# A change to a kernel

A Trainium2 kernel in Tile. Each change is traced through the code before it is run; then its result is given, and at the end why.

## The reference

~~~python
import numpy as np
def setup_inputs():
    batch, dim = 1024, 4096
    return {
        "x": np.random.randn(batch, dim).astype(np.float32),
        "y": np.random.randn(batch, dim).astype(np.float32),
        "axis": -1,
    }
def reference(x: np.ndarray, y: np.ndarray, axis: int) -> np.ndarray:
    return np.sum(np.abs(x - y), axis=axis).astype(np.float32)
import numpy as _np_drawn
_drawn = setup_inputs
def setup_inputs():
    _np_drawn.random.seed(254050287)
    return _drawn()
~~~

## The kernel

This version passes the check below.

~~~python
from contextlib import ExitStack
import concourse.bass as bass
import concourse.tile as tile
from concourse import mybir
from concourse._compat import with_exitstack
F32 = mybir.dt.float32
ABS = mybir.ActivationFunctionType.Abs
AX = mybir.AxisListType.X
F32 = mybir.dt.float32
ABS = mybir.ActivationFunctionType.Abs
AX = mybir.AxisListType.X
PIECES = [1728, 1024, 640, 384, 320]
HALVES = [2048, 2048]
class Entry:
    def __init__(self, nc):
        self.nc = nc
        self.rest = []
        hook = nc.inst_callbacks[-1]
        here = nc.cur_bb.bb.name
        done = []
        def closing(ins):
            if done or nc.cur_bb.bb.name == here or ins.engine != mybir.EngineType.Pool:
                return
            mine = [x.opcode for x in nc.cur_bb.bb.instructions if x.engine == mybir.EngineType.SP]
            if mine.count("EventSemaphore") < 2:
                return
            done.append(ins)
            for x in self.rest:
                nc.cur_bb.bb.instructions.append(x)
        nc.remove_inst_callback(hook)
        nc.push_inst_callback(closing)
        nc.push_inst_callback(hook)
    def put(self, emit, before=None):
        nc = self.nc
        hook = nc.inst_callbacks[-1]
        lower = nc._always_lower_symbolic_ap
        nc.remove_inst_callback(hook)
        nc._always_lower_symbolic_ap = False
        n = len(nc.cur_bb.bb.instructions)
        try:
            emit()
        finally:
            nc._always_lower_symbolic_ap = lower
            nc.push_inst_callback(hook)
        here = nc.cur_bb.bb.instructions
        main = nc.main_func.blocks[0].instructions
        while len(here) > n:
            mine = here.pop(n)
            if before is None:
                self.rest.append(mine)
            else:
                first = next(i for i, x in enumerate(main) if x.engine == mine.engine and x.opcode == before)
                main.insert(first, mine)
@with_exitstack
def kernel_body(ctx, tc, x, y, axis, out):
    nc = tc.nc
    P = nc.NUM_PARTITIONS
    R, C = x.shape
    K = R // P
    xr = x.rearrange("(p k) c -> p k c", p=P, k=K)
    yr = y.rearrange("(p k) c -> p k c", p=P, k=K)
    orr = out.rearrange("(p k) -> p k", p=P, k=K)
    assert sum(PIECES) == C and sum(HALVES) == C
    n_part = len(PIECES) - 1
    n2 = len(HALVES)
    H = K // 2
    entry = Entry(nc)
    put = entry.put
    def sbuf(name, shape):
        return nc.alloc_sbuf_tensor(name, shape, F32, align_bytes=256).ap()
    xa = sbuf("xa_rows", [P, H, C])
    xb = sbuf("xb_rows", [P, H, C])
    yb = sbuf("yb_rows", [P, H, C])
    ro = sbuf("ro_sums", [P, K])
    half = sbuf("half_sums", [P, 2, n2])
    absd = nc.alloc_psum_tensor("abs_piece", [P, C], F32).ap()
    last = sbuf("last_piece", [P, n_part + PIECES[-1]])
    s_first = nc.alloc_semaphore("s_first")
    s_xb = nc.alloc_semaphore("s_xb")
    s_row = [nc.alloc_semaphore(f"s_row{k}") for k in range(H - 1)]
    s_piece = [nc.alloc_semaphore(f"s_piece{i}") for i in range(len(PIECES))]
    s_sub = nc.alloc_semaphore("s_sub")
    s_act = nc.alloc_semaphore("s_act")
    s_end = nc.alloc_semaphore("s_end")
    s_out = nc.alloc_semaphore("s_out")
    for r in (slice(0, 1), slice(1, H)):
        put(lambda: nc.sync.dma_start(out=xa[:, r, :], in_=xr[:, r, :]).then_inc(s_first, 16), before="Drain")
    put(lambda: nc.scalar.dma_start(out=yb, in_=yr[:, 0:H, :]).then_inc(s_first, 16), before="UnconditionalBranch")
    put(lambda: nc.sync.dma_start(out=xb[:, 0:H - 1, :], in_=xr[:, H:K - 1, :]).then_inc(s_xb, 16))
    for k in range(H - 1):
        put(lambda: nc.sync.wait_ge(s_sub, k + 1))
        put(lambda: nc.sync.dma_start(out=yb[:, k, :], in_=yr[:, H + k, :]).then_inc(s_row[k], 16))
    o = 0
    for i, w in enumerate(PIECES):
        c = slice(o, o + w)
        put(lambda: nc.sync.dma_start(out=xb[:, H - 1, c], in_=xr[:, K - 1, c]).then_inc(s_piece[i], 16))
        if i == 0:
            put(lambda: nc.sync.wait_ge(s_sub, H))
        put(lambda: nc.sync.dma_start(out=yb[:, H - 1, c], in_=yr[:, K - 1, c]).then_inc(s_piece[i], 16))
        o += w
    count = [0, 0]
    def sub(tx, ty, waits):
        for s, v in waits:
            put(lambda: nc.vector.wait_ge(s, v))
        put(lambda: nc.vector.tensor_sub(out=tx, in0=tx, in1=ty).then_inc(s_sub, 1))
        count[0] += 1
    def take_back(waits):
        for s, v in waits:
            put(lambda: nc.vector.wait_ge(s, v).then_inc(s, -v))
    def absum(tx, to, sem, out=None):
        put(lambda: nc.scalar.wait_ge(s_sub, count[0]))
        put(lambda: nc.scalar.activation(tx if out is None else out, tx, ABS, accum_out=to).then_inc(sem, 1))
        count[1] += sem is s_act
    for k in range(H):
        sub(xa[:, k, :], yb[:, k, :], [(s_first, 48)] if k == 0 else [])
        absum(xa[:, k, :], ro[:, k:k + 1], s_act)
    take_back([(s_first, 48)])
    sub(xb[:, 0, :], yb[:, 0, :], [(s_xb, 16), (s_row[0], 16)])
    absum(xb[:, 0, :], ro[:, H:H + 1], s_act)
    take_back([(s_xb, 16), (s_row[0], 16)])
    for k in (1, 2):
        o = 0
        for i, w in enumerate(HALVES):
            c = slice(o, o + w)
            sub(xb[:, k, c], yb[:, k, c], [(s_row[k], 16)] if i == 0 else [])
            absum(xb[:, k, c], half[:, k - 1, i:i + 1], s_act)
            o += w
        take_back([(s_row[k], 16)])
    done56 = count[1]
    o = 0
    for i, w in enumerate(PIECES):
        c = slice(o, o + w)
        tx, ty = xb[:, H - 1, c], yb[:, H - 1, c]
        if i == 2:
            put(lambda: nc.vector.wait_ge(s_act, done56))
            put(lambda: nc.vector.reduce_sum(out=ro[:, K - 3:K - 1], in_=half, axis=AX).then_inc(s_end, 1))
        if i < n_part:
            sub(tx, ty, [(s_piece[i], 32)])
            absum(tx, last[:, i:i + 1], s_end, absd[:, c])
        else:
            put(lambda: nc.vector.wait_ge(s_piece[i], 32))
            put(lambda: nc.vector.tensor_sub(out=last[:, n_part:n_part + w], in0=tx, in1=ty).then_inc(s_end, 1))
            put(lambda: nc.vector.wait_ge(s_end, n_part + 2))
            put(lambda: nc.vector.reduce_sum(out=ro[:, K - 1:K], in_=last, axis=AX, apply_absolute_value=True).then_inc(s_end, 1))
        o += w
    take_back([(s, 32) for s in s_piece] + [(s_act, done56), (s_sub, count[0])])
    done = n_part + 3
    put(lambda: nc.sync.wait_ge(s_end, done))
    put(lambda: nc.sync.dma_start(out=orr, in_=ro).then_inc(s_out, 16))
    put(lambda: nc.sync.wait_ge(s_end, done).then_inc(s_end, -done))
    put(lambda: nc.sync.wait_ge(s_out, 16).then_inc(s_out, -16))
_INS = ['x', 'y', 'axis']
_OUTS = [((1024,), 'float32')]
_NUMBERS = {'axis': -1}
def kernel(**inputs):
    import numpy as _np
    import concourse.bacc as _bacc
    import concourse.tile as _tile
    from concourse import mybir as _mybir
    from concourse.bass_utils import run_bass_kernel_spmd as _run
    nc = _bacc.Bacc("TRN2", target_bir_lowering=False, num_devices=1)
    arrays, args = {}, []
    for name in _INS:
        if name in _NUMBERS:
            args.append(_NUMBERS[name])
            continue
        a = _np.ascontiguousarray(inputs[name])
        if a.dtype.kind in "iu":
            a = a.astype(_np.int64)
        arrays[f"in_{name}_dram"] = a
        args.append(nc.dram_tensor(f"in_{name}_dram", a.shape, _mybir.dt.from_np(a.dtype), kind="ExternalInput").ap())
    for i, (shape, dtype) in enumerate(_OUTS):
        dt = _mybir.dt.from_np(_np.dtype(dtype))
        args.append(nc.dram_tensor(f"out_{i}_dram", shape, dt, kind="ExternalOutput").ap())
    with _tile.TileContext(nc) as tc:
        kernel_body(tc, *args)
    r = _run(nc, [arrays], core_ids=[0])
    got = tuple(r.results[0][f"out_{i}_dram"] for i in range(len(_OUTS)))
    return got[0]
~~~

## The check

Each version is built for the chip and then run in the instruction-level simulator with its race detector on. The run must end, and the outputs must be finite and agree with the reference within bounds. A version can fail by a data race, a semaphore race, a deadlock, NaN or inf, wrong values, a read of memory that it has not written, or a refusal by the build. The simulator fills memory that was never written with NaN and refuses most reads of bytes that still belong to an earlier tile. Tile gives a tile its slot at its first write; tiles of one tag take their slots in the order in which the code first writes them, while other ready work may be reordered; a deadlock over slots is found when the kernel is built.

## Change 1, to the kernel above

~~~diff
--- before.py
+++ after.py
@@ -9,7 +9,8 @@
 F32 = mybir.dt.float32
 ABS = mybir.ActivationFunctionType.Abs
 AX = mybir.AxisListType.X
-PIECES = [1728, 1024, 640, 384, 320]
+FRONT = 320
+PIECES = [1664, 1024, 640, 320, 128]
 HALVES = [2048, 2048]
 class Entry:
     def __init__(self, nc):
@@ -25,8 +26,15 @@
             if mine.count("EventSemaphore") < 2:
                 return
             done.append(ins)
+            end = nc.cur_bb.bb.instructions
             for x in self.rest:
-                nc.cur_bb.bb.instructions.append(x)
+                if x.engine != mybir.EngineType.Pool:
+                    end.append(x)
+            late = [x for x in self.rest if x.engine == mybir.EngineType.Pool]
+            def at_end(_):
+                while late:
+                    end.append(late.pop(0))
+            nc.at_finalize(at_end)
         nc.remove_inst_callback(hook)
         nc.push_inst_callback(closing)
         nc.push_inst_callback(hook)
@@ -60,7 +68,7 @@
     xr = x.rearrange("(p k) c -> p k c", p=P, k=K)
     yr = y.rearrange("(p k) c -> p k c", p=P, k=K)
     orr = out.rearrange("(p k) -> p k", p=P, k=K)
-    assert sum(PIECES) == C and sum(HALVES) == C
+    assert FRONT + sum(PIECES) == C and sum(HALVES) == C
     n_part = len(PIECES) - 1
     n2 = len(HALVES)
     H = K // 2
@@ -74,7 +82,8 @@
     ro = sbuf("ro_sums", [P, K])
     half = sbuf("half_sums", [P, 2, n2])
     absd = nc.alloc_psum_tensor("abs_piece", [P, C], F32).ap()
-    last = sbuf("last_piece", [P, n_part + PIECES[-1]])
+    last = sbuf("last_piece", [P, n_part + FRONT + PIECES[-1]])
+    front = last[:, n_part:n_part + FRONT]
     s_first = nc.alloc_semaphore("s_first")
     s_xb = nc.alloc_semaphore("s_xb")
     s_row = [nc.alloc_semaphore(f"s_row{k}") for k in range(H - 1)]
@@ -83,14 +92,19 @@
     s_act = nc.alloc_semaphore("s_act")
     s_end = nc.alloc_semaphore("s_end")
     s_out = nc.alloc_semaphore("s_out")
+    s_neg = nc.alloc_semaphore("s_neg")
+    s_front = nc.alloc_semaphore("s_front")
+    s_pool = nc.alloc_semaphore("s_pool")
     for r in (slice(0, 1), slice(1, H)):
         put(lambda: nc.sync.dma_start(out=xa[:, r, :], in_=xr[:, r, :]).then_inc(s_first, 16), before="Drain")
     put(lambda: nc.scalar.dma_start(out=yb, in_=yr[:, 0:H, :]).then_inc(s_first, 16), before="UnconditionalBranch")
-    put(lambda: nc.sync.dma_start(out=xb[:, 0:H - 1, :], in_=xr[:, H:K - 1, :]).then_inc(s_xb, 16))
+    n46 = (H - 1) * C + FRONT
+    xflat, xbflat = x.rearrange("(p k) c -> p (k c)", p=P, k=K), xb.rearrange("p k c -> p (k c)")
+    put(lambda: nc.sync.dma_start(out=xbflat[:, 0:n46], in_=xflat[:, H * C:H * C + n46]).then_inc(s_xb, 16))
     for k in range(H - 1):
         put(lambda: nc.sync.wait_ge(s_sub, k + 1))
         put(lambda: nc.sync.dma_start(out=yb[:, k, :], in_=yr[:, H + k, :]).then_inc(s_row[k], 16))
-    o = 0
+    o = FRONT
     for i, w in enumerate(PIECES):
         c = slice(o, o + w)
         put(lambda: nc.sync.dma_start(out=xb[:, H - 1, c], in_=xr[:, K - 1, c]).then_inc(s_piece[i], 16))
@@ -117,7 +131,7 @@
     take_back([(s_first, 48)])
     sub(xb[:, 0, :], yb[:, 0, :], [(s_xb, 16), (s_row[0], 16)])
     absum(xb[:, 0, :], ro[:, H:H + 1], s_act)
-    take_back([(s_xb, 16), (s_row[0], 16)])
+    take_back([(s_row[0], 16)])
     for k in (1, 2):
         o = 0
         for i, w in enumerate(HALVES):
@@ -127,7 +141,12 @@
             o += w
         take_back([(s_row[k], 16)])
     done56 = count[1]
-    o = 0
+    put(lambda: nc.gpsimd.wait_ge(s_xb, 16))
+    put(lambda: nc.gpsimd.tensor_scalar(out=front, in0=xb[:, H - 1, 0:FRONT], scalar1=-1.0, scalar2=None, op0=mybir.AluOpType.mult).then_inc(s_neg, 1))
+    put(lambda: nc.gpsimd.wait_ge(s_neg, 1).then_inc(s_neg, -1))
+    put(lambda: nc.gpsimd.wait_ge(s_piece[0], 32))
+    put(lambda: nc.gpsimd.dma_start(out=front, in_=yr[:, K - 1, 0:FRONT], accum_op=mybir.AluOpType.add).then_inc(s_front, 16))
+    o = FRONT
     for i, w in enumerate(PIECES):
         c = slice(o, o + w)
         tx, ty = xb[:, H - 1, c], yb[:, H - 1, c]
@@ -139,11 +158,15 @@
             absum(tx, last[:, i:i + 1], s_end, absd[:, c])
         else:
             put(lambda: nc.vector.wait_ge(s_piece[i], 32))
-            put(lambda: nc.vector.tensor_sub(out=last[:, n_part:n_part + w], in0=tx, in1=ty).then_inc(s_end, 1))
+            put(lambda: nc.vector.tensor_sub(out=last[:, n_part + FRONT:], in0=tx, in1=ty).then_inc(s_end, 1))
+            put(lambda: nc.vector.wait_ge(s_front, 16))
             put(lambda: nc.vector.wait_ge(s_end, n_part + 2))
             put(lambda: nc.vector.reduce_sum(out=ro[:, K - 1:K], in_=last, axis=AX, apply_absolute_value=True).then_inc(s_end, 1))
         o += w
-    take_back([(s, 32) for s in s_piece] + [(s_act, done56), (s_sub, count[0])])
+    take_back([(s, 32) for s in s_piece] + [(s_xb, 16), (s_act, done56), (s_sub, count[0])])
+    put(lambda: nc.vector.sem_inc(s_pool, 1))
+    put(lambda: nc.gpsimd.wait_ge(s_pool, 1).then_inc(s_pool, -1))
+    put(lambda: nc.gpsimd.inc_swdge_sem([s_front], [16], mode="sub"))
     done = n_part + 3
     put(lambda: nc.sync.wait_ge(s_end, done))
     put(lambda: nc.sync.dma_start(out=orr, in_=ro).then_inc(s_out, 16))
~~~

### Trace

1. Hunks in order.
 - `FRONT = 320` and a new `PIECES`.
 - `closing` appends non-Pool instructions at once and hands the Pool ones to `nc.at_finalize`.
 - The assert counts `FRONT`.
 - `last` grows to `[P, 4+320+128]`, with `front = last[:, 4:324]`.
 - Three semaphores are added: `s_neg`, `s_front`, `s_pool`.
 - The `xb` load becomes a flat copy of `n46` columns, and the piece loads start at 320.
 - `s_xb` is no longer taken back after row 4.
 - Five Pool instructions are added: wait, `tensor_scalar`, wait, wait, accumulating `dma_start`.
 - The last `tensor_sub` target moves, and a wait on `s_front` is added.
 - The tail takes back `s_xb`, then passes through `s_pool` to a subtraction of 16 from `s_front`.

2. Sizes. 1664+1024+640+320+128 = 3776, and 3776+320 = 4096, so the assert holds. `n_part` is 4. `last` is 452 floats: columns 0..3 for accumulators, 4..323 for `front`, 324..451 for the final difference of width 128. The slice `last[:, n_part + FRONT:]` is 128 wide, which matches `tx` of the last piece (columns 3968..4095). SBUF grows by 512 bytes on a total near 198,900 bytes, below the roughly 208 KiB usable.

3. Flat load. `n46` = 3·4096+320 = 12608. The source is columns 16384..28991 of the flat row. Row 7 starts at 28672, so the last 320 columns are row 7, columns 0..319. The destination `xbflat[:, 0:12608]` is rows 0..2 of `xb` and row 3, columns 0..319. The partition stays in dim 0 and the run is contiguous. Does a piece load overlap it? The first piece writes `xb[:, 3, 320:1984]`, and the last ends at 4096; the ranges are disjoint.

4. Old `xb` content and `yb`. Nothing wrote `xb` earlier. `yb[:, 3, 0:320]` keeps the early row 3 of y and is read only by `sub(xa[:, 3, :], yb[:, 3, :])`, so no later reader meets stale bytes. The piece loads into `yb` row 3 follow `wait_ge(s_sub, H)` on SP, when 4 subtractions have completed; that wait precedes the first such load and SP issues later ones after it.

5. Pool operands. `tensor_scalar` has `in0=xb[:, 3, 0:320]`, an SBUF output `front`, and an immediate of -1. Neither is PSUM. The input is written solely by the flat load; `wait_ge(s_xb, 16)` needs the full 16, and only that DMA increments `s_xb`, so its bytes have landed. No vector subtraction touches columns 0..319 of row 3.

6. Does the accumulate read `front` too early? The Trainium skill's GPSIMD page warns that consecutive Pool instructions do not wait for each other's cores. Here `then_inc(s_neg, 1)` fires at completion and `wait_ge(s_neg, 1).then_inc(s_neg, -1)` stands before the DMA. `front` therefore holds -x in full, and the DMA adds y, giving y - x. Its source is y row 7, columns 0..319, the same columns. The DMA page ties accumulation to the GpSimd queue, which is where this is issued; both sides are fp32, so no cast arises. Destination elements are named once, and no other DMA accesses `front`.

7. Reader of `last`. Vector executes `wait_ge(s_front, 16)`, then `wait_ge(s_end, n_part + 2)`, then the reduction over 452 columns. `s_front` gets its 16 from this DMA alone. `s_end` increments: 1 from the half reduction, 4 from `absum`, 1 from the final subtraction, total 6 = n_part+2. All 452 columns are written by then, and `apply_absolute_value` turns y - x into the needed magnitude. After the reduction `s_end` is 7 = `done`, matching SP's wait.

8. Could Pool and Vector wait for each other? Pool needs `s_xb` 16 and `s_piece[0]` 32. Both come from SP loads gated by `s_sub` values up to 4, which the first four subtractions supply before any Pool dependence. Vector needs Pool only at `s_front`. SP's later loads need nothing from Pool. No cycle.

9. Is the take-back of `s_xb` ordered after Pool's wait? The vector decrement follows the wait on `s_front`, which follows the DMA, which follows Pool's `wait_ge(s_xb, 16)` and `wait_ge(s_piece[0], 32)` in Pool's stream. The same chain covers `s_piece[0]`, now waited on by both engines. Vector's own first wait for `s_xb` is earlier in its stream.

10. Is `s_front` lowered while Vector may still wait? `sem_inc(s_pool, 1)` stands after Vector's wait on `s_front`. Pool waits for `s_pool` 1, takes it back, and only then runs `inc_swdge_sem([s_front], [16], mode="sub")`. The DMA's increments had all arrived for Vector to pass. Nothing waits on `s_front` afterwards, so the value returns to 0.

11. PSUM. `absd[:, c]` now spans columns 320..3967 over the four pieces, within 4096 fp32 = 8 banks. ScalarE alone writes it and no engine reads it; TensorE is idle. Writes are fp32.

12. Placement of Pool code. The list `end` is the block where `closing` fired; Pool's own order is kept by `late.pop(0)`. Other engines' streams are appended as before. Whether a Pool terminator follows in that block, and what `at_finalize` and `inc_swdge_sem` check, is left out of the printed code. The printed lines show Pool's work going after everything Pool still has in that block, and Vector simply waits at `s_front` until then.

13. The half reduction at `i == 2` waits for `s_act` = `done56`, 4+1+4 = 9, unchanged. The tail takes back 9 from `s_act` and the full `count[0]` from `s_sub`: 4+1+4+4 = 13, matching the 13 `sub` calls. Scalar's last wait on `s_sub` precedes its `s_end` increment, which Vector awaited.

14. Weighing. No memory, semaphore or value fault follows from the lines. The riskiest new access is the accumulating DMA into `front`, closed before by the `s_neg` wait and after by `wait_ge(s_front, 16)`. The remaining doubt is in builder behaviour around the late Pool instructions. The forecast is a pass.

Verdict before the run: it passes the check (chance of passing: 80 in 100).

### Result

The version passed the check.

## Why change 1 passed

A near version deadlocked:

~~~text
DeadlockException: Deadlock detected!
simulate(): machine quiescent with 6 timeline(s) still parked — deadlock:
  Core 0: PL waits for SP, SP waits for PL.
  Core 0: PL is stuck at I-113 (TensorScalarPtr, kernel.py:147): s_xb (Sem101) is 0 and must be >= 16. SP I-58 (DMACopy, kernel.py:105) would add 16, but comes 1 instruction after I-177, where SP is stuck.
  Core 0: SP is stuck at I-177 (EventSemaphore, just before kernel.py:105): barrier_Pool_Activation_PE_DVE_SP_release (Sem97) is 0 and must be >= 1. PL I-180 (EventSemaphore, just after kernel.py:150) would add 4, but comes 3 instructions after I-113, where PL is stuck.
[cut]
~~~

From that version to this one (the hunks that bear on the fault; 2 others are left out):

~~~diff
--- before.py
+++ after.py
@@ -21,22 +21,19 @@
         done = []
         def closing(ins):
-            if nc.cur_bb.bb.name == here or ins.engine != mybir.EngineType.Pool:
+            if done or nc.cur_bb.bb.name == here or ins.engine != mybir.EngineType.Pool:
                 return
-            all_ = nc.cur_bb.bb.instructions
-            if done:
-                done.append(ins)
-                if len(done) == 3:
-                    print("IN", ins.name in [x.name for x in all_], ins.opcode)
-                    for x in self.rest:
-                        if x.engine == mybir.EngineType.Pool:
-                            all_.append(x)
-                return
-            mine = [x.opcode for x in all_ if x.engine == mybir.EngineType.SP]
+            mine = [x.opcode for x in nc.cur_bb.bb.instructions if x.engine == mybir.EngineType.SP]
             if mine.count("EventSemaphore") < 2:
                 return
             done.append(ins)
+            end = nc.cur_bb.bb.instructions
             for x in self.rest:
                 if x.engine != mybir.EngineType.Pool:
-                    all_.append(x)
+                    end.append(x)
+            late = [x for x in self.rest if x.engine == mybir.EngineType.Pool]
+            def at_end(_):
+                while late:
+                    end.append(late.pop(0))
+            nc.at_finalize(at_end)
         nc.remove_inst_callback(hook)
         nc.push_inst_callback(closing)
~~~

The easiest place to break is where Pool's new stream lands relative to the closing barrier. Pool's `tensor_scalar` waits for `s_xb` 16. The load that supplies it is an SP instruction appended by `closing`, and in the near version it comes one instruction after the barrier release wait I-177. SP passes that wait only when Pool's I-180 adds 4.

The near version appended Pool's work at the third Pool callback that `done` recorded (`if len(done) == 3:`). That was too early: I-180 came 3 instructions after I-113, so Pool waited for SP's load while SP waited for Pool's release.

This version appends only the other engines' instructions at once, stores Pool's in `late`, and lets `nc.at_finalize(at_end)` add them to `end`. Pool's release then precedes its wait on `s_xb`; the printed lines show the deferral, and the pass is consistent with that order. The kernel before the change put no Pool work in `rest`. The rule comes from the message: an engine may not wait for work that sits behind a barrier it has yet to release.

After that, `s_neg` orders the negation before the accumulating DMA, and `wait_ge(s_front, 16)` orders the DMA before the final reduction. The two hunks left out of the diff are not shown, and the near version's run ended at the deadlock.

On a chip. No chip run of this version is shown, and a pass in the simulator leaves that open.

The trace in hindsight. The forecast was right, but its deadlock check missed the barrier.

Step 8 is false twice. "SP's later loads need nothing from Pool": the message shows the `s_xb` load behind I-177, which needs Pool's +4. "Both come from SP loads gated by `s_sub` values up to 4": the `s_xb` load stands before the first `wait_ge(s_sub, k + 1)`, so no `s_sub` value gates it. Its "Vector needs Pool only at `s_front`" is doubtful too: the barrier's name lists DVE, and Vector's instructions are appended by the same loop as SP's, though the message prints no Vector wait.

Step 12 came nearest, with Pool's work "going after everything Pool still has in that block", but did not name the barrier; it rested on the unprinted action of `at_finalize`. Step 14 called the accumulating DMA the riskiest new access, but left its remaining doubt on the late Pool instructions, and the near version failed on their placement.

The pass shows that, in the simulator, none of step 12's open points (a Pool terminator, `at_finalize`, `inc_swdge_sem`) made the version fail; it does not show whether such a terminator follows.

To carry over. When hand-placed instructions are added to an engine that takes part in a closing barrier, check that its release comes before any wait on work another engine issues after that barrier.
